# A change to a kernel

A Trainium2 kernel in raw Bass. Each change is traced through the code before it is run; then its result is given, and at the end why.

## The inputs

From the reference program:

~~~python
D_MODEL = 2048
BATCH = 1
SEQ = 256
DEPTH = 2
DEC_BATCH = 8
DEC_SEQ = 8
PAST_LEN = 2048
PAGE_SIZE = 128
N_A_LAYERS = DEPTH // 2
N_B_LAYERS = DEPTH - N_A_LAYERS
CONV_A_WIDTH = 31
FFN_CONV_WIDTH = 3
D_FF = ((8 * D_MODEL // 3 + 255) // 256) * 256
HEAD_DIM = 64
N_HEADS = D_MODEL // HEAD_DIM
N_KV_HEADS = max(1, N_HEADS // 8)
GROUP = N_HEADS // N_KV_HEADS
WINDOW = 128
BLOCK = WINDOW
DN_ALPHA = (2.0 * DEPTH) ** 0.25
DN_BETA = (8.0 * DEPTH) ** -0.25
LN_EPS = 1e-5
NEG_BIG = -1e30
kernel_name = 'yoco_conformer_swa_sink_decoder_step'
_drawn_inputs = setup_inputs
def setup_inputs(seed: int = 0) -> dict:
    key = jax.random.key(seed)
    ks = jax.random.split(key, 32)
    nrm = lambda k, shape, scale: jax.random.normal(k, shape, dtype=jnp.float32) * scale
    D, F, KVW = D_MODEL, D_FF, N_KV_HEADS * HEAD_DIM
    return {
        'x_prompt': nrm(ks[0], (BATCH, SEQ, D), 1.0),
        'x_sample': nrm(ks[1], (DEC_BATCH, DEC_SEQ, D), 1.0),
        'state_conv_a': nrm(ks[2], (N_A_LAYERS, DEC_BATCH, CONV_A_WIDTH - 1, D), 0.5),
        'state_ffn_conv': nrm(ks[3], (DEPTH, DEC_BATCH, FFN_CONV_WIDTH - 1, F), 1.0),
        'cache_k_win': nrm(ks[4], (DEC_BATCH, WINDOW, N_KV_HEADS, HEAD_DIM), 1.0),
        'cache_v_win': nrm(ks[5], (DEC_BATCH, WINDOW, N_KV_HEADS, HEAD_DIM), 1.0),
        'a_w_in': nrm(ks[6], (N_A_LAYERS, D, 2 * D), D ** -0.5),
        'a_b_in': nrm(ks[7], (N_A_LAYERS, 2 * D), 0.02),
        'a_w_dw': nrm(ks[8], (N_A_LAYERS, CONV_A_WIDTH, D), CONV_A_WIDTH ** -0.5),
        'a_b_dw': nrm(ks[9], (N_A_LAYERS, D), 0.02),
        'a_norm_g': 1.0 + nrm(ks[10], (N_A_LAYERS, D), 0.02),
        'a_norm_b': nrm(ks[11], (N_A_LAYERS, D), 0.02),
        'a_w_out': nrm(ks[12], (N_A_LAYERS, D, D), D ** -0.5 * DN_BETA),
        'a_b_out': nrm(ks[13], (N_A_LAYERS, D), 0.02),
        'w_kv': nrm(ks[14], (D, 2 * KVW), D ** -0.5),
        'b_w_q': nrm(ks[15], (N_B_LAYERS, D, N_HEADS * HEAD_DIM), D ** -0.5),
        'b_sinks': nrm(ks[16], (N_B_LAYERS, N_HEADS), 0.5),
        'b_w_o': nrm(ks[17], (N_B_LAYERS, N_HEADS * HEAD_DIM, D), (N_HEADS * HEAD_DIM) ** -0.5 * DN_BETA),
        'f_w_up': nrm(ks[18], (DEPTH, D, 2 * F), D ** -0.5),
        'f_w_dw': nrm(ks[19], (DEPTH, FFN_CONV_WIDTH, F), FFN_CONV_WIDTH ** -0.5),
        'f_b_dw': nrm(ks[20], (DEPTH, F), 0.02),
        'f_w_down': nrm(ks[21], (DEPTH, F, D), F ** -0.5 * DN_BETA),
        'ln_mix_g': 1.0 + nrm(ks[22], (DEPTH, D), 0.02),
        'ln_mix_b': nrm(ks[23], (DEPTH, D), 0.02),
        'ln_ffn_g': 1.0 + nrm(ks[24], (DEPTH, D), 0.02),
        'ln_ffn_b': nrm(ks[25], (DEPTH, D), 0.02),
    }
def setup_inputs(seed=0):
    import zlib
    import numpy as np
    out = dict(_drawn_inputs(seed))
    spreads = {}
    factors = {'a_b_dw': 5.772,
     'a_norm_g': 8.0,
     'a_norm_b': 8.0,
     'a_b_out': 3.623,
     'b_sinks': 4.59,
     'f_b_dw': 8.0}
    for name, (base, spread) in spreads.items():
        noise = np.random.default_rng([zlib.crc32(name.encode()), seed]).standard_normal(out[name].shape)
        drawn = base * np.exp(spread * noise) if base else spread * noise
        out[name] = __import__('jax').numpy.asarray(drawn.astype(out[name].dtype))
    for name, factor in factors.items():
        out[name] = (out[name] * factor).astype(out[name].dtype)
    return out
~~~

## The kernel

This version passes the check below. Parts that the changes do not touch are left out, as marked.

~~~python
from contextlib import ExitStack, nullcontext
from collections import namedtuple
import numpy as np
import concourse.bass as bass
from concourse import mybir
F32 = mybir.dt.float32
F32R = mybir.dt.float32r
ALU = mybir.AluOpType
ACT = mybir.ActivationFunctionType
AXX = mybir.AxisListType.X
P = 128
D = 2048
KD = D // P
SEQ = 256
NB, NQ = 8, 8
NS = NB * NQ
T = SEQ + NS
# ... lines 18 to 20 left out
LAYERS = 2
CW = 31
HIST = CW - 1
FW = 3
SEG = 8
NSEG = T // SEG
PSEG = SEQ // SEG
SEGW = HIST + SEG
HD = 64
NH = 32
WINDOW = 128
SKEYS = WINDOW + NQ
ALPHA = float((2.0 * LAYERS) ** 0.25)
EPS = 1e-5
QSCALE = float(HD ** -0.5)
# ... lines 36 to 40 left out
MASKED = 1e35
TX = T + 2
DEFERRED = 7
# ... lines 44 to 46 left out
GQ = KD // 2
UNITS = 2
ROUNDS = 2 * NB // UNITS
Phase = namedtuple("Phase", "name base groups kt")
def phases():
    out, base = {}, 0
    order = [("w_in", 2 * KD, 8), ("w_out", KD, 8)]
    for l in range(LAYERS):
        if l == 1:
            order += [("w_kv", 4, 8), ("w_q", KD, 8), ("w_o0", KD, 4), ("w_o1", KD, 4)]
        for h in range(2):
            order += [(f"up{l}{h}", 2 * HALF, 8), (f"down{l}{h}", KD, HALF // 2)]
    for name, groups, kt in order:
        out[name] = Phase(name, base, groups, kt)
        base += groups
    return out
PARAMS = [("b_in", (2 * KD, 1)), ("w_dw", (KD, CW)), ("b_dw", (KD, 1)), ("norm_g", (KD, 1)), ("norm_b", (KD, 1)),
# ... lines 64 to 71 stand in the diff
        n = int(np.prod(shape))
        out[name] = (at, n, shape)
        at += n
    return out, at
def trunk_kernel(nc, io):
    ph = phases()
    pcols, n_params = columns(PARAMS)
    ccols, n_consts = columns(CONSTS)
    with ExitStack() as ctx:
        def sb(name, shape, dt=F32):
            return ctx.enter_context(nc.sbuf_tensor(name, shape, dt))
        def sem(name):
            return ctx.enter_context(nc.semaphore(name))
        def bank(name):
# ... lines 86 to 99 left out
        probs_t = rows4[:, :, :].rearrange("p a b -> p (a b)")[:, 0:6 * P]
        ffn_in = sb("ffn_in", [P, KF, NB, FW - 1])
        ffn_out = sb("ffn_out", [P, KF, NB + 1, FW - 1])
        gate_s = sb("gate_s", [P, NB, FW - 1 + NQ])
        with nc.sbuf_tensor("conv_y", [P, KD, T], F32) as conv_y, \
                nc.sbuf_tensor("u_pad", [P, HIST + T], F32) as u_pad, \
                nc.sbuf_tensor("u_seg", [P, NSEG, SEGW], F32) as u_seg, \
                nc.sbuf_tensor("hist", [P, KD, NB, HIST], F32) as hist, \
# ... lines 108 to 114 stand in the diff
                nc.sbuf_tensor("qo", [P, KD, T], F32) as qo, \
                nc.sbuf_tensor("q_st", [P, 2, SEQ], F32) as q_st, \
                nc.sbuf_tensor("q_s", [P, 2, NB, 8, NQ], F32) as q_s, \
                nc.sbuf_tensor("probs", [P, 2, 3, P], F32) as probs, \
                nc.sbuf_tensor("smx", [P, 6, 6], F32) as smx, \
                nc.sbuf_tensor("mrow", [P, T], F32) as mrow:
            pass
        with nc.sbuf_tensor("behind_h", [P, DEFERRED, 2, T], F32R), \
                nc.sbuf_tensor("ux", [P, 2, KD, TX], F32R) as ux:
# ... lines 124 to 128 left out
        acc = [bank("acc0"), bank("acc1")]
        sc = [bank("sc0"), bank("sc1")]
        pt = [bank("pt0"), bank("pt1")]
        ot = bank("ot")
        st = bank("st")
# ... lines 134 to 136 left out
        def const(name):
            a, n, shape = ccols[name]
            v = consts[:, a:a + n]
            return v.rearrange("p (i t) -> p i t", t=shape[1]) if len(shape) == 2 else v
        ident, ones_mean, ones_tile = const("ident"), const("ones_mean"), const("ones_tile")
        v_t = work[:, :, :]
        probs_s = [ffn_out[:, :, :, :].rearrange("p a b c -> p (a b c)")[:, b * UNITS * SKEYS:(b + 1) * UNITS * SKEYS]
                   .rearrange("p (u k) -> p u k", u=UNITS) for b in range(2)]
        work_flat = work[:, :, :].rearrange("p a b -> p (a b)")
        s_probs_t, s_probs_tn = work_flat[:, 0:UNITS * P], work_flat[:, UNITS * P:2 * UNITS * P]
# ... lines 147 to 151 left out
        raw_loaded = [sem(f"raw_loaded{s}") for s in range(4)]
        hi_ready, lo_ready = sem("hi_ready"), sem("lo_ready")
        multiplied = sem("multiplied")
        bank_read = [sem("bank_read0"), sem("bank_read1")]
        x_loaded = [sem(f"x_loaded{b}") for b in range(NBT)]
        tables_loaded = sem("tables_loaded")
        rhs_hi_ready, rhs_ready = sem("rhs_hi_ready"), sem("rhs_ready")
        zero_ready = sem("zero_ready")
        hist_loaded, state_saved, useg_built = sem("hist_loaded"), sem("state_saved"), sem("useg_built")
        prod_ready, parts_joined = sem("prod_ready"), sem("parts_joined")
        products_summed, sum_taken = sem("products_summed"), sem("sum_taken")
        dve_taps, pool_taps, conv0_done = sem("dve_taps"), sem("pool_taps"), sem("conv0_done")
        shift_ready, shift_taken, shifted = sem("shift_ready"), sem("shift_taken"), sem("shifted")
        squared, square_added = sem("squared"), sem("square_added")
        sum_added, sq_added = sem("sum_added"), sem("sq_added")
        mean_taken = sem("mean_taken")
        mean_ready, mean_squared, moments_ready = sem("mean_ready"), sem("mean_squared"), sem("moments_ready")
        var_ready, std_ready, rstd_ready = sem("var_ready"), sem("std_ready"), sem("rstd_ready")
        centered, scaled, applied = sem("centered"), sem("scaled"), sem("applied")
        ffn_in_loaded, ffn_out_saved = sem("ffn_in_loaded"), sem("ffn_out_saved")
        gate_taken, taps_done, gelu_done = sem("gate_taken"), sem("taps_done"), sem("gelu_done")
# ... lines 173 to 178 stand in the diff
        s_scores_ready, s_scores_read, s_step = sem("s_scores_ready"), sem("s_scores_read"), sem("s_step")
        s_exp_done, s_turned, s_taken = sem("s_exp_done"), sem("s_turned"), sem("s_taken")
        s_out_ready, s_out_read = sem("s_out_ready"), sem("s_out_read")
        att_hi_ready, att_ready = sem("att_hi_ready"), sem("att_ready")
        last_applied, y_saved = sem("last_applied"), sem("y_saved")
        ux_hi_ready, ux_ready, rows_ready = sem("ux_hi_ready"), sem("ux_ready"), sem("rows_ready")
        fix_step, gate_fixed = sem("fix_step"), sem("gate_fixed")
        mid_fix, mid_scaled, mid_shifted, mid_applied = (sem(f"mid_{n}") for n in ("fix", "scaled", "shifted", "applied"))
        late_scaled, late_shifted = sem("late_scaled"), sem("late_shifted")
        late_applied, late_hi_ready, late_ready = sem("late_applied"), sem("late_hi_ready"), sem("late_ready")
# ... lines 189 to 195 left out
            return chunk(p, ip, par_, 0) + 2
        def bank_count(p, ip):
            return p.base // 2 + ip + 1
        RHS_X, RHS_CONV = 0, NBT
        ATT = [(slice(0, 2), slice(0, SEQ)), (slice(2, GQ), slice(0, SEQ)), (slice(0, GQ), slice(SEQ, T)),
# ... lines 201 to 206 stand in the diff
        def over_tiles(row, n):
            return bass.AP(row.tensor, row.offset, [row.ap[0], [0, n], [1, T]])
        order = list(ph.values())
        after = {a.name: b for a, b in zip(order, order[1:])}
        block = ctx.enter_context(nc.Block())
        @block.sync
        def _(sp):
            def load(p, ip, par_, wait=True, chunks=(0, 1)):
                for j in chunks:
# ... lines 216 to 219 left out
                    sp.dma_start(w_raw[:, slot, 0:n], io[p.name][2 * ip + par_, :, j * n:(j + 1) * n]
                                 ).then_inc(raw_loaded[slot], 16)
            for p in order:
                first = 0
                if p.base == 0:
                    def load_x(b):
                        lo, hi = BATCHES[b]
                        sp.dma_start(xr[:, lo:hi, :], io["x"][:, lo:hi, :]).then_inc(x_loaded[b], 16)
# ... lines 228 to 238 left out
                    sp.dma_start(params[:, :], io["params"]).then_inc(tables_loaded, 16)
                    sp.dma_start(consts[:, :], io["consts"]).then_inc(tables_loaded, 16)
                    sp.dma_start(hist[:, 0, :, :], io["conv_state"][:, 0]).then_inc(hist_loaded, 16)
                    load(p, 1, 1)
                    sp.dma_start(hist[:, 1:KD, :, :], io["conv_state"][:, 1:KD]).then_inc(hist_loaded, 16)
# ... lines 244 to 246 left out
            for lo, hi in BATCHES[2:]:
# ... lines 248 to 252 left out
                sp.dma_start(io["y"][:, lo:hi, :], xr[:, lo:hi, :]).then_inc(y_saved, 16)
            sp.wait_ge(y_saved, 16 * (NBT - 2))
        @block.gpsimd
        def _(pool):
            def conv_taps(i):
                for n in range(1, POOL_TAPS):
# ... lines 259 to 261 left out
                    pool.tensor_tensor(prods[:, n, :], prods[:, n, :], prods[:, n - 1, :], ALU.add
                                       ).then_inc(pool_taps, 1)
            conv_taps(0)
            pool.dma_start(ffn_in[:, :, :, :], io["ffn_state"][0]).then_inc(ffn_in_loaded, 16)
            pool.dma_start(io["kc_out"], io["k_cache"][:, NQ:WINDOW, :]).then_inc(kv_saved, 16)
            pool.dma_start(io["vc_out"], io["v_cache"][:, NQ:WINDOW, :]).then_inc(kv_saved, 16)
            with pool.Fori(1, KD - 1) as i:
                conv_taps(i)
            pool.wait_ge(h_ready, KF)
# ... lines 271 to 277 stand in the diff
            pool.dma_start(io["k_new"], k_t[:, :, :]).then_inc(kv_saved, 16)
            pool.dma_start(io["v_new"], v_t).then_inc(kv_saved, 16)
            pool.wait_ge(h_ready, 2 * KF)
            pool.dma_start(io["ffn_state_out"][1], ffn_out[:, :, :, :]).then_inc(ffn_out_saved, 16)
            pool.wait_ge(state_saved, 16 * KD)
# ... lines 283 to 285 left out
        def _(pe):
            def project_chunk(p, ip, par_, j, hi, lo, rhs_wait=None, width=T):
                slot = 2 * par_ + j
                if j == 0 and not (p.base == 0 and isinstance(ip, int) and ip == 0):
                    pe.wait_ge(bank_read[par_], bank_count(p, ip) - 1)
                pe.wait_ge(lo_ready, splits(p, ip, par_, j))
                for i in range(p.kt):
# ... lines 293 to 296 left out
                    out = acc[par_][:, 0:width]
# ... lines 298 to 300 left out
                    mm = pe.matmul(out, wl, hi[:, k, 0:width], start=False, stop=last)
                mm.then_inc(multiplied, 1)
# ... lines 303 to 305 left out
            def project_first_pair(p, hi, lo, event):
                for par_ in range(2):
                    if p.base:
                        pe.wait_ge(bank_read[par_], bank_count(p, 0) - 1)
                for b, (first, end) in enumerate(BATCHES):
                    pe.wait_ge(rhs_ready, event + b + 1)
                    for par_ in range(2):
                        for k in range(first, end):
# ... lines 314 to 321 left out
                            mm = pe.matmul(out, wl, hi[:, k, :], start=False, stop=(k == KD - 1))
                            if i == p.kt - 1:
                                n = {(0, 0): 1, (1, 0): 0, (0, 1): 2, (1, 1): 1}[(par_, j)]
                                if n:
                                    mm.then_inc(multiplied, n)
# ... lines 327 to 340 left out
            def find_shift(p, n):
                pe.wait_ge(bank_read[0], bank_count(p, 0))
                pe.matmul(st[:, 0:T], ones_tile, xr[:, 0, :], start=True, stop=True).then_inc(shift_ready, 1)
# ... lines 344 to 359 left out
            def finish_moments(p, n):
                pe.wait_ge(bank_read[1], bank_count(p, p.groups // 2 - 1))
                pe.matmul(st[:, 0:T], ones_mean, xr[:, KD - 1, :], start=False, stop=True).then_inc(mean_ready, 1)
                pe.wait_ge(squared, KD * (n + 1))
                pe.matmul(ot[:, 0:T], ones_mean, work[:, 1, :], start=False, stop=True).then_inc(moments_ready, 1)
            p = ph["w_in"]
            def add_moments(i, between=None):
                first, last = isinstance(i, int) and i == 0, isinstance(i, int) and i == KD - 1
                pe.wait_ge(shifted, i + 1)
                mm = pe.matmul(st[:, 0:T], ones_mean, conv_y[:, i, :], start=first, stop=last)
                if last:
                    mm.then_inc(mean_ready, 1)
# ... lines 372 to 374 left out
                pe.matmul(ot[:, 0:T], ones_mean, work[:, 1, :], start=first, stop=last).then_inc(
# ... lines 376 to 382 left out
            pe.matmul(pt[1][:, 0:T], ones_tile, conv_y[:, 0, :], start=True, stop=True).then_inc(shift_ready, 1)
# ... lines 384 to 390 left out
            def sum_products():
                for n in range(POOL_TAPS):
                    pe.wait_ge(prod_ready, POOL_TAPS * (KD - 1) + n + 1)
                    pe.matmul(pt[0][:, 0:T], ident, prods[:, n, :], start=(n == 0),
# ... lines 395 to 423 left out
            p = ph["w_q"]
            def turn_v():
                pe.wait_ge(bank_read[0], bank_count(ph["w_kv"], 1))
                pe.wait_ge(bank_read[1], bank_count(ph["w_kv"], 1))
                for b in range(2):
# ... lines 429 to 454 stand in the diff
                        tr = pe.transpose(pt[r][:, c * P:(c + 1) * P], probs[:, r, c, :], ident)
                tr.then_inc(probs_turned, 1)
            def weigh_values(pair, par_, a, first=False):
                t = 2 * pair + par_
# ... lines 459 to 511 stand in the diff
                if h is not None:
                    sample_scores(h)
                project_chunk(p, ip, 0, 1, xhx, xlx, width=TX)
                turn_probs(ip - 1, 1)
                weigh_values(ip - 1, 0, a1, first=isinstance(ip, int) and ip == 1)
# ... lines 517 to 521 left out
                turn_probs(ip, 0)
                weigh_values(ip - 1, 1, a1)
                if h is not None:
                    sample_values(h)
                scores(ip, 1, a2)
            project_chunk(p, 0, 0, 0, xhx, xlx, width=TX)
            turn_v()
# ... lines 529 to 535 stand in the diff
                q_pair(ip, 0, 0)
            for ip in range(KD // 4, KD // 2):
                q_pair(ip, 0 if ip == KD // 4 else 1, 1, h=ip - KD // 4)
            last = KD // 2 - 1
            p = ph["w_o0"]
            ah, al = xh[:, 0:GQ, :], xl[:, 0:GQ, :]
            pe.wait_ge(att_ready, 3)
            for g in range(KD):
# ... lines 544 to 549 left out
                if g == 1:
                    turn_probs(last, 1)
# ... lines 552 to 575 left out
        def _(act):
            def split_hi(p, ip, par_, wait=True, chunks=(0, 1)):
                for j in chunks:
                    slot, n = 2 * par_ + j, p.kt * P
                    act.wait_ge(raw_loaded[slot], 16 * bank_count(p, ip))
                    if wait:
                        act.wait_ge(multiplied, chunk(p, ip, par_, j) - 3)
                    act.copy(w_hi[:, slot, 0:n], w_raw[:, slot, 0:n]).then_inc(hi_ready, 1)
# ... lines 584 to 596 left out
            def square(n, k, src, dst):
                act.wait_ge(shifted, KD * n + k + 1)
                act.activation(dst, src, ACT.Square).then_inc(squared, 1)
            def find_std(n):
                act.wait_ge(mean_ready, n + 1)
                act.copy(shift, st[:, 0:T]).then_inc(mean_taken, 1)
# ... lines 603 to 605 left out
                act.activation(rstd, rstd, ACT.Sqrt, bias=const("eps")).then_inc(std_ready, 1)
# ... lines 607 to 615 left out
            def late_affine(l, s):
                lo, hi = LATE[s]
                act.wait_ge(late_shifted, NLATE * l + s + 1)
                for k in range(lo, hi):
                    act.activation(xr[:, k, :], xr[:, k, :], ACT.Identity, bias=par("mix_b")[:, k + KD * l, :],
                                   scale=par("mix_g")[:, k + KD * l, :]).then_inc(late_applied, 1)
                act.wait_ge(late_applied, KD * l + hi)
                act.copy(xh[:, lo:hi, :], xr[:, lo:hi, :]).then_inc(late_hi_ready, 1)
            def norm(n, src, fn, g, b, l, nxt, rhs):
# ... lines 625 to 628 left out
                for bt, (lo, hi) in enumerate(BATCHES):
# ... lines 630 to 632 left out
                    for k in range(lo, hi):
                        act.activation(src[:, k, :], src[:, k, :], fn, bias=par(b)[:, k + KD * l, :],
                                       scale=par(g)[:, k + KD * l, :]).then_inc(applied, 1)
                    if rhs is not None:
                        act.wait_ge(applied, KD * m + hi)
                        act.copy(xh[:, lo:hi, :], src[:, lo:hi, :]).then_inc(rhs_hi_ready, 1)
# ... lines 639 to 641 left out
            for bt, (lo, hi) in enumerate(BATCHES):
                act.wait_ge(x_loaded[bt], 16)
                act.copy(xh[:, lo:hi, :], xr[:, lo:hi, :]).then_inc(rhs_hi_ready, 1)
# ... lines 645 to 659 left out
            def glu(i, end, first=False):
                act.wait_ge(multiplied, group_done(p, i, 0))
                act.activation(work[:, 0, :], acc[0][:, 0:T], ACT.Sigmoid, bias=par("b_in")[:, i + KD, :]
                               ).then_inc(bank_read[0], 1)
# ... lines 664 to 666 left out
                act.wait_ge(bank_read[1], bank_count(p, i))
# ... lines 668 to 702 left out
            act.copy(prods[:, POOL_TAPS - 1, :], pt[0][:, 0:T]).then_inc(sum_taken, 1)
# ... lines 704 to 710 left out
            def residual(p, n):
# ... lines 712 to 728 left out
                def body(ip, end):
# ... lines 730 to 736 left out
                    else:
# ... lines 738 to 740 left out
                        act.wait_ge(bank_read[1], bank_count(p, ip))
# ... lines 742 to 750 left out
            def ffn(l):
# ... lines 752 to 757 left out
                for h in range(2):
                    p = ph[f"up{l}{h}"]
                    def body(i, end, early=False, fixed=False):
# ... lines 761 to 769 left out
                        act.activation(work[:, 0, :], acc[0][:, 0:T], ACT.Identity, bias=par("f_b_dw")[:, tile, :],
                                       scale=taps[:, 2:3])
# ... lines 772 to 776 left out
                        act.wait_ge(bank_read[0], bank_count(p, i))
                        act.activation(work[:, 0, :], work[:, 0, :], ACT.Gelu).then_inc(gelu_done, 1)
                        act.wait_ge(bank_read[1], bank_count(p, i))
                        act.copy(hh[:, i, :], work[:, 1, :]).then_inc(h_hi_ready, 1)
# ... lines 781 to 793 left out
            def mid_affine(s):
                lo, hi = MID[s]
                act.wait_ge(mid_shifted, s + 1)
                for k in range(lo, hi):
                    act.activation(xr[:, k, :], xr[:, k, :], ACT.Identity, bias=par("ffn_b")[:, k, :],
                                   scale=par("ffn_g")[:, k, :]).then_inc(mid_applied, 1)
# ... lines 800 to 806 left out
            p = ph["w_q"]
            def take_probs(pair, par_):
                t = 2 * pair + par_
# ... lines 810 to 812 left out
                act.copy(probs_t[:, 0:3 * P], pt[0][:, 0:3 * P])
                act.copy(probs_t[:, 3 * P:6 * P], pt[1][:, 0:3 * P]).then_inc(probs_taken, 1)
            def exponentials(pair, par_, a):
                t = 2 * pair + par_
# ... lines 817 to 825 left out
            def sample_exponentials(h):
                a = s_units(h)[0]
                act.wait_ge(s_step, 6 * h + 2)
                for u in range(UNITS):
                    act.activation(probs_s[h % 2][:, u, :], probs_s[h % 2][:, u, :], ACT.Exp, bias=s_negmax[:, u:u + 1],
                                   accum_out=s_rowsum[:, u:u + 1])
                act.activation(s_sinkexp, s_negmax, ACT.Exp, bias=par("sinks_s")[:, a, :]).then_inc(s_exp_done, 1)
            def sample_take_probs(h):
                act.wait_ge(s_turned, h + 1)
                if h == 0:
                    act.wait_ge(kv_saved, 64)
# ... lines 837 to 843 stand in the diff
            def q_pair(ip, a, h=None, end=False):
                nxt = (after[p.name], 0) if end else (p, ip + 1)
                if h is not None:
                    sample_exponentials(h)
                split_hi(*nxt, 0)
# ... lines 849 to 852 left out
                if end:
                    act.wait_ge(multiplied, chunk(p, ip, 1, 0) + 1)
                    act.wait_ge(out_read, GQ)
                    att_hi(0)
                    att_hi(1)
                split_hi(*nxt, 1)
                take_probs(ip, 0)
                if end:
                    act.wait_ge(s_out_read, NB)
                    att_hi(2)
# ... lines 863 to 873 stand in the diff
            with act.Fori(1, KD // 4) as ip:
                q_pair(ip, 0)
            for ip in range(KD // 4, KD // 2):
                q_pair(ip, 1, h=ip - KD // 4, end=(ip == KD // 2 - 1))
            last = KD // 2 - 1
            p = ph["w_o0"]
            for g in range(KD):
# ... lines 881 to 897 left out
                if g == 11:
                    act.wait_ge(s_out_read, 2 * NB)
# ... lines 900 to 905 left out
            norm(4, xr, ACT.Identity, "ffn_g", "ffn_b", 1, None, None)
        @block.vector
        def _(dve):
# ... lines 909 to 932 left out
            def find_rstd(n):
                dve.wait_ge(moments_ready, n + 1)
                dve.wait_ge(mean_squared, n + 1)
                dve.tensor_tensor(rstd, ot[:, 0:T], work[:, 0, :], ALU.subtract).then_inc(var_ready, 1)
# ... lines 937 to 942 left out
            def unscaled_lo(n, k):
                hi, lo, name, l = unscaled[n]
                dve.wait_ge(ux_hi_ready, (KD + 2) * (n - 1) + 2 + k + 1)
                dve.scalar_tensor_tensor(lo[:, k, 0:T], xr[:, k, :], par(name + "_g")[:, k + KD * l, :],
                                         hi[:, k, 0:T].bitcast(F32), ALU.mult, ALU.subtract).then_inc(ux_ready, 1)
# ... lines 948 to 965 left out
            def fix_gate(l, i):
# ... lines 967 to 969 left out
                dve.tensor_tensor(work[:, 1, :], acc[0][:, 0:T], rstd, ALU.mult).then_inc(fix_step, 1)
# ... lines 971 to 976 left out
            def fix_value(l, i):
                steps = 4 * (DEFERRED * l + i)
                dve.tensor_tensor(work[:, 1, :], acc[1][:, 0:T], rstd, ALU.mult).then_inc(fix_step, 1)
# ... lines 980 to 983 left out
            def norm(n, src, nxt, rhs):
# ... lines 985 to 993 left out
                dve.tensor_tensor(rstd, ot[:, 0:T], work[:, 0, :], ALU.subtract).then_inc(var_ready, 1)
# ... lines 995 to 999 left out
                def scale(bt):
                    lo, hi = BATCHES[bt]
                    dve.wait_ge(centered, NBT * m + bt + 1)
                    dve.tensor_tensor(src[:, lo:hi, :], src[:, lo:hi, :], over_tiles(rstd, hi - lo),
                                      ALU.mult).then_inc(scaled, 1)
# ... lines 1005 to 1019 left out
                if rhs is None:
                    lo, hi = BATCHES[-1]
                    dve.wait_ge(scaled, NBT * (m + 1))
                    for k in range(lo, hi):
                        at = k + KD * (LAYERS - 1)
# ... lines 1025 to 1045 left out
            def conv_taps(i, first=False):
# ... lines 1047 to 1059 left out
                for tap in range(2, DVE_TAPS):
                    dst = sums[tap % 2]
# ... lines 1062 to 1101 left out
            def residual(p, scale, n, side_by_side=True):
# ... lines 1103 to 1125 left out
                def body(ip, end):
                    for par_ in range(2):
# ... lines 1128 to 1149 left out
                        dve.tensor_tensor(acc_sq, acc_sq, work[:, 1, :], ALU.add).then_inc(sq_added, 1)
# ... lines 1151 to 1165 left out
            def ffn(l, n_norm, rhs):
# ... lines 1167 to 1170 left out
                for h in range(2):
                    p = ph[f"up{l}{h}"]
                    def body(i, end, early=False, fixed=False):
# ... lines 1174 to 1183 left out
                        dve.scalar_tensor_tensor(gy[:, 1:SEQ], acc[0][:, 0:SEQ - 1], taps[:, 1:2], gy[:, 1:SEQ],
                                                 ALU.mult, ALU.add).then_inc(taps_done, 1)
                        dve.scalar_tensor_tensor(gy_s, gate_s[:, :, 1:1 + NQ], taps[:, 1:2], gy_s,
                                                 ALU.mult, ALU.add).then_inc(taps_done, 1)
                        dve.wait_ge(taps_done, 3 * tile + 1)
                        dve.scalar_tensor_tensor(gy[:, 2:SEQ], acc[0][:, 0:SEQ - 2], taps[:, 0:1], gy[:, 2:SEQ],
                                                 ALU.mult, ALU.add).then_inc(taps_done, 1)
                        dve.wait_ge(taps_done, 3 * tile + 2)
                        dve.scalar_tensor_tensor(gy_s, gate_s[:, :, 0:NQ], taps[:, 0:1], gy_s,
                                                 ALU.mult, ALU.add).then_inc(bank_read[0], 1)
# ... lines 1194 to 1200 left out
                        if fixed:
                            dve.scalar_tensor_tensor(work[:, 1, :], acc[1][:, 0:T], acc[1][:, T + 1:T + 2], gy,
                                                     ALU.add, ALU.mult).then_inc(bank_read[1], 1)
                        else:
                            dve.tensor_tensor(work[:, 1, :], gy, acc[1][:, 0:T], ALU.mult).then_inc(bank_read[1], 1)
# ... lines 1206 to 1223 left out
            def fix_bank(par_, steps):
                dve.tensor_tensor(acc[par_][:, 0:T], acc[par_][:, 0:T], rstd, ALU.mult).then_inc(mid_fix, 1)
                dve.wait_ge(mid_fix, steps + 1)
                dve.scalar_tensor_tensor(acc[par_][:, 0:T], mrow[:, :], acc[par_][:, T:T + 1], acc[par_][:, 0:T],
                                         ALU.mult, ALU.add).then_inc(mid_fix, 1)
# ... lines 1229 to 1236 left out
            for ip, dst in enumerate([k_t, v_t]):
                for par_ in range(2):
                    dve.wait_ge(multiplied, group_done(p, ip, par_))
                    fix_bank(par_, 2 * (2 * ip + par_))
                    dve.tensor_scalar(dst[:, par_, :], acc[par_][:, 0:T], acc[par_][:, T + 1:T + 2], None, ALU.add
                                      ).then_inc(bank_read[par_], 1)
# ... lines 1243 to 1246 left out
            def softmax_max(pair, par_, a):
# ... lines 1248 to 1250 left out
                dist = const("dist").rearrange("p a b -> p (a b)")
                for r in range(2):
                    dve.wait_ge(scores_ready, 2 * t + r + 1)
                    dve.scalar_tensor_tensor(probs[:, r, :, :].rearrange("p a b -> p (a b)"), dist,
                                             const("negslope")[:, 8 * a + 8 * r + t, :], sc[r][:, 0:3 * P],
                                             ALU.mult, ALU.add).then_inc(scores_read, 1)
# ... lines 1257 to 1263 left out
                for r in range(2):
                    dve.tensor_scalar(negmax[:, 2 * r:2 * r + 2], rm[:, r, 0:2], par("sinks")[:, 8 * a + 8 * r + t, :],
                                      -1.0, ALU.max, ALU.mult).then_inc(softmax_step, 1)
            def softmax_divide(pair, par_):
                t = 2 * pair + par_
                dve.wait_ge(exp_done, t + 1)
                dve.tensor_tensor(denom, rowsum, sinkexp, ALU.add).then_inc(softmax_step, 1)
# ... lines 1271 to 1273 left out
                for r in range(2):
                    dve.tensor_scalar(probs[:, r, 0, :], probs[:, r, 0, :], rdenom[:, 2 * r:2 * r + 1], None,
                                      ALU.mult).then_inc(softmax_step, 1)
                    dve.tensor_scalar(probs[:, r, 1:3, :], probs[:, r, 1:3, :], rdenom[:, 2 * r + 1:2 * r + 2], None,
                                      ALU.mult).then_inc(softmax_step, 1)
            def take_out(pair, par_):
                t = 2 * pair + par_
                dve.wait_ge(out_ready, t + 1)
                dve.tensor_copy(qo[:, t, 0:SEQ], ot[:, 0:SEQ]).then_inc(out_read, 1)
            def take_q(ip, par_, a):
# ... lines 1284 to 1290 stand in the diff
            def sample_max(h):
                a = s_units(h)[0]
                pr = probs_s[h % 2]
                if h == 0:
                    dve.wait_ge(ffn_out_saved, 16)
                elif h > 1:
# ... lines 1297 to 1303 stand in the diff
                dve.tensor_reduce(s_negmax, pr, AXX, ALU.max).then_inc(s_step, 1)
                dve.wait_ge(s_step, 6 * h + 1)
                dve.tensor_scalar(s_negmax, s_negmax, par("sinks_s")[:, a, :], -1.0, ALU.max, ALU.mult
                                  ).then_inc(s_step, 1)
            def sample_divide(h):
                pr = probs_s[h % 2]
                dve.wait_ge(s_exp_done, h + 1)
                dve.tensor_tensor(s_denom, s_rowsum, s_sinkexp, ALU.add).then_inc(s_step, 1)
                dve.wait_ge(s_step, 6 * h + 3)
                dve.reciprocal(s_rdenom, s_denom).then_inc(s_step, 1)
                dve.wait_ge(s_step, 6 * h + 4)
                for u in range(UNITS):
                    dve.tensor_scalar(pr[:, u, :], pr[:, u, :], s_rdenom[:, u:u + 1], None, ALU.mult
                                      ).then_inc(s_step, 1)
# ... lines 1318 to 1327 stand in the diff
                dve.tensor_tensor(xl[:, tiles, cols], qo[:, tiles, cols], xh[:, tiles, cols], ALU.subtract
                                  ).then_inc(att_ready, 1)
            def q_pair(ip, a, h=None, end=False, start=False):
                nxt = (after[p.name], 0) if end else (p, ip + 1)
                if h is not None:
# ... lines 1333 to 1397 left out
_OUT = {
    "y": (P, KD, T),
    "conv_state_out": (P, KD, NB + 1, HIST),
    "ffn_state_out": (LAYERS, P, KF, NB + 1, FW - 1),
    "k_new": (P, 2, T),
    "v_new": (P, 2, T),
    "kc_out": (NB, WINDOW - NQ, 4 * HD),
    "vc_out": (NB, WINDOW - NQ, 4 * HD),
# ... lines 1406 to 1409 left out
def _feature_tiles(v):
    v = v.reshape(v.shape[:-1] + (v.shape[-1] // P, P))
    return np.moveaxis(np.moveaxis(v, -1, 0), -1, 1)
def _pack(table, values):
    cols = []
    for name, shape in table:
        v = np.asarray(values[name], np.float32)
        cols.append(np.broadcast_to(v, (P,) + v.shape[1:]).reshape(P, -1))
    return np.concatenate(cols, axis=1)
def _constants():
    row = np.arange(P, dtype=np.float32)[:, None]
    col = np.arange(P, dtype=np.float32)[None, :]
    own = np.where(row >= col, row - col, MASKED)
    before = np.where(col >= row, WINDOW + row - col, MASKED)
# ... lines 1424 to 1435 stand in the diff
    import concourse.bacc as _bacc
    from concourse.bass_utils import run_bass_kernel_spmd as _run
    a = {k: np.asarray(v) for k, v in inputs.items()}
    tokens = np.concatenate([a["x_prompt"].reshape(SEQ, D), a["x_sample"].reshape(NS, D)])
    wq = a["b_w_q"][0].reshape(D, 2, 2, 8, HD).transpose(0, 1, 3, 2, 4).reshape(D, D)
    wo = a["b_w_o"][0].reshape(2, 2, 8, HD, D).transpose(0, 2, 1, 3, 4).reshape(D, D)
# ... lines 1442 to 1445 left out
    arrays["w_kv"], arrays["w_q"] = _stream(a["w_kv"]), _stream(wq)
    arrays["w_o0"], arrays["w_o1"] = _stream(wo[:D // 2]), _stream(wo[D // 2:])
    for l in range(LAYERS):
        up = _stream(a["f_w_up"][l]).reshape(2, KF, P, D)
        for h in range(2):
            part = slice(h * HALF, (h + 1) * HALF)
# ... lines 1452 to 1454 left out
    arrays["ffn_state"] = np.stack([_feature_tiles(s) for s in a["state_ffn_conv"]])
    kc = a["cache_k_win"].reshape(NB, WINDOW, 2, P)
    arrays["k_cache_t"] = kc.transpose(3, 2, 0, 1)
    arrays["k_cache"] = a["cache_k_win"].reshape(NB, WINDOW, 4 * HD)
    arrays["v_cache"] = a["cache_v_win"].reshape(NB, WINDOW, 4 * HD)
    def per_layer(v):
        v = np.stack([_feature_tiles(x) for x in v], axis=1)
        return v.reshape(P, -1, 1)
    sinks = a["b_sinks"][0]
    arrays["params"] = _pack(PARAMS, {
# ... lines 1465 to 1467 left out
        "f_w_dw": np.concatenate([_feature_tiles(x) for x in a["f_w_dw"]], axis=1),
# ... lines 1469 to 1475 left out
    io, feed = {}, {}
    for name, v in arrays.items():
        v = np.ascontiguousarray(v)
        feed[f"in_{name}"] = v
        io[name] = nc.dram_tensor(f"in_{name}", v.shape, F32, kind="ExternalInput").ap()
    for name, shape in _OUT.items():
        io[name] = nc.dram_tensor(f"out_{name}", shape, F32, kind="ExternalOutput").ap()
# ... lines 1483 to 1491 left out
    new = [tokens_of(o["k_new"]), tokens_of(o["v_new"])]
# ... lines 1493 to 1497 left out
~~~

## The check

Each version is built for the chip and then run in the instruction-level simulator with its race detector on. The run must end, and the outputs must be finite and agree with the reference within bounds. A version can fail by a data race, a semaphore race, a deadlock, NaN or inf, wrong values, a read of memory that it has not written, or a refusal by the build. The simulator fills memory that was never written with NaN and refuses most reads of bytes that still belong to an earlier tile.

## Change 1, to the kernel above

~~~diff
--- before.py
+++ after.py
@@ -64,8 +64,8 @@
           ("b_out", (KD, 1)), ("f_w_dw", (LAYERS * KF, FW)), ("f_b_dw", (LAYERS * KF, 1)),
           ("mix_g", (LAYERS * KD, 1)), ("mix_b", (LAYERS * KD, 1)), ("ffn_g", (LAYERS * KD, 1)),
           ("ffn_b", (LAYERS * KD, 1)), ("sinks", (NH, 1)), ("sinks_s", (2, 1))]
-CONSTS = [("ident", (P,)), ("ones_mean", (P,)), ("ones_tile", (P,)), ("dist", (3, P)), ("dist_s", (SKEYS,)),
-          ("negslope", (NH, 1)), ("negslope_s", (2, 1)), ("eps", (1,))]
+CONSTS = [("ident", (P,)), ("ones_mean", (P,)), ("ones_tile", (P,)), ("dist", (3, P)), ("dist_s", (SKEYS + WINDOW,)),
+          ("negslope", (NH, 1)), ("negslope_s", (2, 1)), ("eps", (1,)), ("own_rows", (UNITS,))]
 def columns(table):
     at, out = 0, {}
     for name, shape in table:
@@ -108,7 +108,7 @@
                 nc.sbuf_tensor("prods", [P, POOL_TAPS, T], F32) as prods:
             pass
         with nc.sbuf_tensor("k_t", [P, 2, T], F32) as k_t, \
-                nc.sbuf_tensor("kc_t", [P, 2, NB, WINDOW], F32) as kc_t, \
+                nc.sbuf_tensor("kc_t", [P, 2, NB, SKEYS], F32) as kc_t, \
                 nc.sbuf_tensor("v_c", [P, NB, 4 * HD], F32) as v_c, \
                 nc.sbuf_tensor("v_p", [P, 2, 4 * HD], F32) as v_p, \
                 nc.sbuf_tensor("v_n", [P, NB, 4 * HD], F32) as v_n, \
@@ -173,6 +173,7 @@
         h_hi_ready, h_ready = sem("h_hi_ready"), sem("h_ready")
         cache_loaded, kv_saved = sem("cache_loaded"), sem("kv_saved")
         v_transposed, v_taken = sem("v_transposed"), sem("v_taken")
+        new_keys_placed, q_ready = sem("new_keys_placed"), sem("q_ready")
         scores_ready, scores_read, softmax_step = sem("scores_ready"), sem("scores_read"), sem("softmax_step")
         exp_done, probs_turned, probs_taken = sem("exp_done"), sem("probs_turned"), sem("probs_taken")
         out_ready, out_read = sem("out_ready"), sem("out_read")
@@ -201,6 +202,12 @@
                (slice(GQ, KD), slice(0, T))]
         def s_bank(h):
             return sc[0] if h > ROUNDS // 2 and h % 2 else st
+        def cached(u):
+            return slice(NQ * u, NQ * u + WINDOW)
+        def new_keys(u):
+            return slice(WINDOW * (1 - u), WINDOW * (1 - u) + NQ)
+        def own(v):
+            return v.rearrange("p a (i u) k -> p a i u k", u=UNITS)
         def s_units(h):
             a, first = h // (ROUNDS // 2), UNITS * (h % (ROUNDS // 2))
             return a, [first + u for u in range(UNITS)]
@@ -271,7 +278,9 @@
             pool.dma_start(io["ffn_state_out"][0], ffn_out[:, :, :, :]).then_inc(ffn_out_saved, 16)
             pool.dma_start(ffn_in[:, :, :, :], io["ffn_state"][1]).then_inc(ffn_in_loaded, 16)
             pool.wait_ge(multiplied, 2 * ph["w_kv"].base)
-            pool.dma_start(kc_t[:, :, :, :], io["k_cache_t"]).then_inc(cache_loaded, 16)
+            for u in range(UNITS):
+                pool.dma_start(own(kc_t[:, :, :, :])[:, :, :, u, cached(u)], own(io["k_cache_t"])[:, :, :, u, :]
+                               ).then_inc(cache_loaded, 16)
             pool.dma_start(v_c[:, :, :], io["v_cache"].rearrange("n k c -> k n c")).then_inc(cache_loaded, 16)
             pool.wait_ge(bank_read[0], bank_count(ph["w_kv"], 1))
             pool.wait_ge(bank_read[1], bank_count(ph["w_kv"], 1))
@@ -429,26 +438,27 @@
                     for a in range(2):
                         pe.transpose(pt[0][:, b * 256 + a * P:b * 256 + (a + 1) * P],
                                      v_t[:, a, b * P:(b + 1) * P], ident)
-                for n in range(NB):
-                    dst = [sc[0], sc[1], pt[1], ot][n // 2]
+                rows = UNITS * NQ
+                for m in range(NB // UNITS):
+                    dst, at = [pt[1], ot][m // 2], (m % 2) * 256
                     for a in range(2):
-                        tr = pe.transpose(dst[0:NQ, (n % 2) * 256 + a * P:(n % 2) * 256 + (a + 1) * P],
-                                          v_t[:, a, SEQ + n * NQ:SEQ + (n + 1) * NQ], ident)
+                        tr = pe.transpose(dst[0:rows, at + a * P:at + (a + 1) * P],
+                                          v_t[:, a, SEQ + m * rows:SEQ + (m + 1) * rows], ident)
                 tr.then_inc(v_transposed, 1)
             def scores(pair, par_, a, first=False):
                 t = 2 * pair + par_
-                pe.wait_ge(bank_read[par_], bank_count(p, pair))
-                if first:
-                    pe.wait_ge(v_taken, 1)
-                else:
+                pe.wait_ge(q_ready, t + 1)
+                if not first:
                     pe.wait_ge(scores_read, 2 * t)
                 for r in range(2):
                     rows = slice(HD * r, HD * r + HD)
                     pe.matmul(sc[r][:, 0:P], q_st[rows, par_, 0:P], k_t[rows, a, 0:P], start=True, stop=True)
                     pe.matmul(sc[r][:, P:3 * P], q_st[rows, par_, P:2 * P], k_t[rows, a, 0:2 * P],
                               start=True, stop=True).then_inc(scores_ready, 1)
-            def turn_probs(pair, par_):
+            def turn_probs(pair, par_, first=False):
                 t = 2 * pair + par_
+                if first:
+                    pe.wait_ge(v_taken, 1)
                 pe.wait_ge(softmax_step, 10 * t + 10)
                 for r in range(2):
                     for c in range(3):
@@ -459,53 +469,48 @@
                 pe.wait_ge(probs_taken, t + 1)
                 if not first:
                     pe.wait_ge(out_read, t)
+                rows = [slice(HD * r, HD * r + HD) for r in range(2)]
+                head = [slice((2 * a + r) * HD, (2 * a + r + 1) * HD) for r in range(2)]
                 for r in range(2):
-                    rows, head = slice(HD * r, HD * r + HD), slice((2 * a + r) * HD, (2 * a + r + 1) * HD)
-                    pr = [probs_t[:, (3 * r + c) * P:(3 * r + c + 1) * P] for c in range(3)]
-                    pe.matmul(ot[rows, 0:P], v_p[:, 0, head], pr[0], start=True, stop=True)
-                    pe.matmul(ot[rows, P:2 * P], v_p[:, 0, head], pr[1], start=True, stop=False)
-                    mm = pe.matmul(ot[rows, P:2 * P], v_p[:, 1, head], pr[2], start=False, stop=True)
+                    pe.matmul(ot[rows[r], 0:2 * P], v_p[:, 0, head[r]], probs_t[:, 3 * r * P:(3 * r + 2) * P],
+                              start=True, stop=False)
+                for r in range(2):
+                    mm = pe.matmul(ot[rows[r], P:2 * P], v_p[:, 1, head[r]], probs_t[:, (3 * r + 2) * P:(3 * r + 3) * P],
+                                   start=False, stop=True)
                 mm.then_inc(out_ready, 1)
             def sample_scores(h):
                 a, batch = s_units(h)
                 bank = s_bank(h)
                 if h == 0:
-                    pe.wait_ge(cache_loaded, 32)
+                    pe.wait_ge(cache_loaded, 48)
+                    pe.wait_ge(new_keys_placed, UNITS)
                 if h == GQ // 2 + 1:
                     pe.wait_ge(scores_read, 2 * KD)
                 elif h:
                     pe.wait_ge(s_out_read, UNITS * (h if h <= GQ // 2 else h - 1))
                 for u, n in enumerate(batch):
-                    new = slice(SEQ + n * NQ, SEQ + (n + 1) * NQ)
                     for half in range(2):
                         rows = slice(HD * half, HD * half + HD)
                         q = q_s[rows, a, n, :, :].rearrange("p g q -> p (g q)")
-                        pe.matmul(bank[rows, u * SKEYS:u * SKEYS + WINDOW], q, kc_t[rows, a, n, :],
-                                  start=True, stop=True)
-                        mm = pe.matmul(bank[rows, u * SKEYS + WINDOW:(u + 1) * SKEYS], q, k_t[rows, a, new],
+                        mm = pe.matmul(bank[rows, u * SKEYS:(u + 1) * SKEYS], q, kc_t[rows, a, n, :],
                                        start=True, stop=True)
                 mm.then_inc(s_scores_ready, 1)
             def sample_turn(h):
                 bank = s_bank(h)
                 pe.wait_ge(s_step, 6 * h + 6)
                 for u in range(UNITS):
-                    pe.transpose(bank[:, u * P:(u + 1) * P], probs_s[h % 2][:, u, 0:WINDOW], ident)
-                    tr = pe.transpose(bank[0:NQ, (UNITS + u) * P:(UNITS + u + 1) * P],
-                                      probs_s[h % 2][:, u, WINDOW:SKEYS], ident)
-                tr.then_inc(s_turned, 1)
+                    pe.transpose(bank[:, u * P:(u + 1) * P], probs_s[h % 2][:, u, cached(u)], ident)
+                both = probs_s[h % 2].rearrange("p u k -> p (u k)")[:, WINDOW:WINDOW + UNITS * NQ]
+                pe.transpose(bank[0:UNITS * NQ, UNITS * P:(UNITS + 1) * P], both, ident).then_inc(s_turned, 1)
             def sample_values(h):
                 a, batch = s_units(h)
                 bank = s_bank(h)
                 pe.wait_ge(s_taken, h + 1)
+                heads, new = slice(2 * a * HD, 2 * (a + 1) * HD), slice(0, UNITS * NQ)
                 for u, n in enumerate(batch):
-                    for half in range(2):
-                        rows = slice(HD * half, HD * half + HD)
-                        head = slice((2 * a + half) * HD, (2 * a + half + 1) * HD)
-                        cols = slice(u * P + HD * half, u * P + HD * half + HD)
-                        pe.matmul(bank[rows, u * HD:(u + 1) * HD], v_c[:, n, head], s_probs_t[:, cols],
-                                  start=True, stop=False)
-                        mm = pe.matmul(bank[rows, u * HD:(u + 1) * HD], v_n[0:NQ, n, head], s_probs_tn[0:NQ, cols],
-                                       start=False, stop=True)
+                    out = bank[:, u * P:(u + 1) * P]
+                    pe.matmul(out, v_c[:, n, heads], s_probs_t[:, u * P:(u + 1) * P], start=True, stop=False)
+                    mm = pe.matmul(out, v_n[new, n, heads], s_probs_tn[new, 0:P], start=False, stop=True)
                 mm.then_inc(s_out_ready, 1)
             def q_pair(ip, a1, a2, h=None):
                 project_chunk(p, ip, 0, 0, xhx, xlx, width=TX)
@@ -529,7 +534,7 @@
             project_chunk(p, 0, 0, 1, xhx, xlx, width=TX)
             scores(0, 0, 0, first=True)
             project_group(p, 0, 1, xhx, xlx, width=TX)
-            turn_probs(0, 0)
+            turn_probs(0, 0, first=True)
             scores(0, 1, 0)
             q_pair(1, 0, 0)
             with pe.Fori(2, KD // 4) as ip:
@@ -837,7 +842,8 @@
                 else:
                     act.wait_ge(s_out_ready, h)
                 act.copy(s_probs_t, s_bank(h)[:, 0:UNITS * P])
-                act.copy(s_probs_tn[0:NQ, :], s_bank(h)[0:NQ, UNITS * P:2 * UNITS * P]).then_inc(s_taken, 1)
+                new = slice(0, UNITS * NQ)
+                act.copy(s_probs_tn[new, 0:P], s_bank(h)[new, UNITS * P:(UNITS + 1) * P]).then_inc(s_taken, 1)
             def att_hi(b):
                 tiles, cols = ATT[b]
                 act.copy(xh[:, tiles, cols], qo[:, tiles, cols]).then_inc(att_hi_ready, 1)
@@ -863,11 +869,19 @@
                 exponentials(ip, 1, a)
             act.wait_ge(v_transposed, 1)
             act.copy(v_p[:, :, :], pt[0][:, :].rearrange("p (b c) -> p b c", b=2))
-            for n2, src in enumerate([sc[0], sc[1], pt[1], ot]):
-                cp = act.copy(v_n[0:NQ, 2 * n2:2 * n2 + 2, :], src[0:NQ, :].rearrange("p (b c) -> p b c", b=2))
+            new = slice(0, UNITS * NQ)
+            own_n = v_n[:, :, :].rearrange("p (d i u) c -> p d i u c", i=2, u=UNITS)
+            for d, src in enumerate([pt[1], ot]):
+                for u in range(UNITS):
+                    cp = act.activation(own_n[new, d, :, u, :], src[new, :].rearrange("p (i c) -> p i c", i=2),
+                                        ACT.Identity, scale=const("own_rows")[new, u:u + 1])
             cp.then_inc(v_taken, 1)
             split_hi(p, 1, 0)
             exponentials(0, 0, 0)
+            for u in range(UNITS):
+                act.copy(own(kc_t[:, :, :, :])[:, :, :, u, new_keys(u)],
+                         own(k_t[:, :, SEQ:T].rearrange("p a (n q) -> p a n q", q=NQ))[:, :, :, u, :]
+                         ).then_inc(new_keys_placed, 1)
             split_hi(p, 1, 1)
             take_probs(0, 0)
             exponentials(0, 1, 0)
@@ -1284,7 +1298,8 @@
                 dve.wait_ge(multiplied, group_done(p, ip, par_))
                 fix_bank(par_, 2 * (4 + 2 * ip + par_))
                 c2 = acc[par_][:, T + 1:T + 2]
-                dve.tensor_scalar(q_st[:, par_, :], acc[par_][:, 0:SEQ], c2, QSCALE, ALU.add, ALU.mult)
+                dve.tensor_scalar(q_st[:, par_, :], acc[par_][:, 0:SEQ], c2, QSCALE, ALU.add, ALU.mult
+                                  ).then_inc(q_ready, 1)
                 dve.tensor_scalar(q_s[:, a, :, 2 * ip + par_ - 8 * a, :],
                                   acc[par_][:, SEQ:T].rearrange("p (n q) -> p n q", q=NQ), c2, QSCALE,
                                   ALU.add, ALU.mult).then_inc(bank_read[par_], 1)
@@ -1297,7 +1312,8 @@
                     dve.wait_ge(s_turned, h - 1)
                 dve.wait_ge(s_scores_ready, h + 1)
                 for u in range(UNITS):
-                    dve.scalar_tensor_tensor(pr[:, u, :], const("dist_s"), const("negslope_s")[:, a, :],
+                    dve.scalar_tensor_tensor(pr[:, u, :], const("dist_s")[:, u * WINDOW:u * WINDOW + SKEYS],
+                                             const("negslope_s")[:, a, :],
                                              s_bank(h)[:, u * SKEYS:(u + 1) * SKEYS], ALU.mult, ALU.add
                                              ).then_inc(s_scores_read, 1)
                 dve.wait_ge(s_scores_read, UNITS * (h + 1))
@@ -1318,10 +1334,14 @@
             def sample_take_out(h):
                 a, batch = s_units(h)
                 dve.wait_ge(s_out_ready, h + 1)
-                for u, n in enumerate(batch):
-                    dve.tensor_copy(qo[:, GQ * a:GQ * (a + 1), SEQ + n * NQ:SEQ + (n + 1) * NQ],
-                                    s_bank(h)[:, u * HD:(u + 1) * HD].rearrange("p (t q) -> p t q", q=NQ)
-                                    ).then_inc(s_out_read, 1)
+                for half in range(2):
+                    rows = slice(HD * half, HD * half + HD)
+                    for u, n in enumerate(batch):
+                        at = u * P + HD * half
+                        cp = dve.tensor_copy(qo[rows, GQ * a:GQ * (a + 1), SEQ + n * NQ:SEQ + (n + 1) * NQ],
+                                             s_bank(h)[rows, at:at + HD].rearrange("p (t q) -> p t q", q=NQ))
+                        if half == 1:
+                            cp.then_inc(s_out_read, 1)
             def att_lo(b):
                 tiles, cols = ATT[b]
                 dve.wait_ge(att_hi_ready, b + 1)
@@ -1424,12 +1444,14 @@
     q = (np.arange(P) % NQ).astype(np.float32)[:, None]
     key = np.arange(SKEYS, dtype=np.float32)[None, :]
     d = WINDOW + q - key
+    dist_s = np.where((d >= 0) & (d <= WINDOW), d, MASKED)
     slopes = np.float32(2.0) ** (np.float32(-8.0) * np.arange(1, NH + 1, dtype=np.float32) / np.float32(NH))
     return {
         "ident": np.eye(P), "ones_mean": np.full((P, P), 1.0 / D),
         "ones_tile": np.full((P, P), 1.0 / P), "dist": np.stack([own, before, own], axis=1),
-        "dist_s": np.where((d >= 0) & (d <= WINDOW), d, MASKED),
+        "dist_s": np.concatenate([dist_s, dist_s[:, 0:WINDOW]], axis=1),
         "eps": np.full((P, 1), EPS), "negslope": -slopes[None, :, None],
+        "own_rows": (np.arange(P)[:, None] // NQ == np.arange(UNITS)[None, :]),
         "negslope_s": -np.repeat(slopes.reshape(2, 2 * 8), NQ, axis=1).T[:, :, None],
     }
 def kernel(**inputs):
~~~

### Trace

1. Hunks in order.
 - CONSTS: `dist_s` grows from 136 to 264 columns; `own_rows` (2) is new.
 - `kc_t`: last dim grows from 128 to 136, 512 B more per partition.
 - Semaphores `new_keys_placed` and `q_ready`; helpers `cached`, `new_keys`, `own`.
 - Pool: the key cache load becomes two DMAs on `cache_loaded`.
 - PE `turn_v`: two batches per transpose, into `pt[1]` and `ot` only.
 - PE `scores`: waits on `q_ready`; the `v_taken` wait moves to `turn_probs`.
 - PE `weigh_values`: two matmuls per head instead of three.
 - PE `sample_scores`, `sample_turn`, `sample_values`: wider operands.
 - ACT: `s_probs_tn`, masked `v_n`, and new keys copied into `kc_t`.
 - DVE: `q_ready` on the `q_st` write, a `dist_s` window, and `sample_take_out` by halves.
 - Host: tables.

2. Key layout. `cached(0)`=0:128 and `new_keys(0)`=128:136; `cached(1)`=8:136 and `new_keys(1)`=0:8. Each pair tiles 0:136 exactly. For n=2i+u, the DMA writes [128][2][4][128] and ACT writes [128][2][4][8], on disjoint bytes. `cache_loaded` totals 2·16+16=48, which `pe.wait_ge(cache_loaded, 48)` needs in full. `new_keys_placed` reaches 2, matching `UNITS`. The ACT source `k_t` is finished: `turn_v` waited both `bank_read` counts of `w_kv` ip 1, and ACT waited `v_transposed`. Every byte of `kc_t` has a writer before its read.

3. Distance table. u=0 takes columns 0:136. u=1 takes 128:264: the eight new-key distances, then distances 0..127. That matches the layout and ends exactly at 264. `own_rows` is (128,2), cast to float32 in `_pack`. Closed.

4. SBUF space. The attention group is k_t 2560, kc_t 8704, v_c 8192, v_p 2048, v_n 8192, qo 20480, q_st 2048, q_s 4096, probs 3072, smx 144, mrow 1280: 60,816 B against 60,304 before. Tables add 520 B. The persistent tensors are partly left out, so no whole total can be formed.

5. New values. For m=0..3, `dst` is `pt[1]` for m=0,1 and `ot` for m=2,3, offset 0 or 256, rows u·8+q. `own_n` splits n as (d i u), with d=m//2 and i=m%2. The scale is 1 on rows 8u..8u+7 and 0 on the other eight of the sixteen, whose PSUM data is written and finite. `v_n[0:16, n]` therefore has eight live rows and eight zeros. m=3 gives n=6,7 at `ot` columns 256:512: correct.

6. Sample round h=0. Scores fill columns 0:136 and 136:272. `both` is flat columns 128:144: unit 0's 128:136 and unit 1's 0:8. The transpose gives 16 rows in 256:384, and ACT copies `[0:16, 0:128]`. In `sample_values` u=1, `s_probs_tn` rows 0..7 meet zero rows of `v_n`, and rows 8..15 are live. The output is 128×128; `sample_take_out` reads only the blocks whose partition half equals the column half, at u·128+64·half. `s_out_read` rises 2 per round, 16 after eight, so the waits on `NB` and `2 * NB` still fit.

7. Does a second `start=True` destroy a sum? In `sample_values`, unit 0 finishes both matmuls before unit 1 starts. In `weigh_values`, r=0 and r=1 starts are interleaved, but on partitions 0:64 and 64:128. The Trainium skill's PSUM page says the clear covers only the quadrants written, so r=1's start leaves r=0's bits. Columns 0:128 never see a `stop=True`; that page calls `last_mm` without effect on hardware. Sums are v_p0·(c0,c1), then v_p1·c2, as before.

8. Moved `v_taken`. `scores(0,0)` writes `sc[0]` and `sc[1]`, which `turn_v` no longer uses, so that wait is not needed there. `pt[1]` is next overwritten by `turn_probs(0, 0, first=True)`, after `v_taken`; `ot` later still. `k_t` is earlier on DVE than `q_ready`. Closed.

9. Removed wait in `scores`: `pe.wait_ge(bank_read[par_], bank_count(p, pair))`. In `take_q` that increment hangs on the second DVE instruction, the write of `q_s`. The new `q_ready` hangs on the first, the write of `q_st`. For `scores` itself t+1 is right: it reads `q_st`. But the old wait also ordered `q_s` before later PE reads. Who orders `q_s` now?

10. First sample round. The last pair with a=0 is ip=3, par 1, t=7, writing `q_s[:, 0, :, 7, :]` and then incrementing `bank_read[1]`. PE ends `q_pair(3)` with `scores(3, 1, ...)`, which passes at `q_ready` ≥ 8, before that `q_s` write need even have started. Next comes `q_pair(4, 0, 1, h=0)`: `project_chunk(p, 4, 0, 0)`, then at once `sample_scores(0)`. It reads `q_s[rows, 0, n, :, :]`, all eight g, including g=7.

11. Candidate closing lines.
 - `project_chunk(p, 4, 0, 0)` waits `bank_read[0]` ≥ `bank_count(p,4)-1`. That is parity 0 of ip 3, incremented by `take_q(3, 0)`, before `take_q(3, 1)`.
 - `cache_loaded` and `new_keys_placed` are from the start of the phase.
 - h=0 has no `s_out_read` wait; `scores_read` ≥ 14 in `scores(3,1)` belongs to t=6.
 - `bank_read[1]` is next waited in the parity 1 chunk, after `sample_scores(0)`.
 - `lo_ready` ≥ `splits(p, 4, 0, 0)` remains. Its producer and place in DVE's `q_pair` are left out. ACT issues `split_hi(*nxt, 0)` early in `q_pair`, ahead of `split_hi(*nxt, 1)`, and the `w_hi` slot is free once (3,0,0) is multiplied. That split can be made well before parity 1 is projected, so no printed line makes this wait cover the `q_s` write.

12. Is the distance in time a guard? One chunk of matmuls stands between the two, and the DVE write is short, so values would likely be right. No semaphore states the order, however, and a race detector looks for that. Before the change, `bank_read[1]` ≥ `bank_count(p,3)` gave it.

13. Later rounds. h=1..3 read a=0 again, after the `bank_read[1]` wait of the parity 1 chunk in `q_pair(4)`. The a=1 rounds run in the `w_o0` phase, whose lines are partly left out.

14. Weighing. The index maps, masks, bank use and counts all close. The one open access is `q_s` group 7, written by `take_q(3, 1)` and read by `sample_scores(0)`, whose only ordering wait was replaced by a signal fired one instruction too early. A hidden placement of the low split after that `take_q` could still order it. The forecast is a data race on `q_s`.

Verdict before the run: it fails with a data race (chance of passing: 42 in 100).

### Result

The version failed with a data race.

~~~text
RaceCondition: Single-core race (core 0)
READ(q_s) without proper synchronization with prior op WRITE(q_s) which is DVE instruction #1372, but this READ is only synchronized with DVE instructions through #1371.
Prior Instruction I-10323 : DVE TensorScalarPtr out=[dt.float32@q_s_set:R[DVE_tmp_10321][[1024, 128], [64, 8], [1, 8]]] in=[dt.float32@acc1_set+256:[[512, 128], [1, 64]], dt.float32@acc1_set+321:[[512, 128], [1, 1]], 0.125] op0=AluOpType.add reverse0=False op1=AluOpType.mult reverse1=False apply_transpose=False is_tensor_scalar_addr=False is_scalar_tensor_tensor=False is_tensor_tensor_scan=False negate_second_output=False  update:S[bank_read1]++1
Current Instruction I-3749 :  PE Matmult wait:S[new_keys_placed]>=2 out=[dt.float32@st_set:[[512, 64], [1, 136]]] in=[dt.float32@kc_t_set:[[2176, 64], [1, 136]], dt.float32@q_s_set:[[1024, 64], [1, 64]]] start_tensor_calc=True stop_tensor_calc=True tile_size=(64, 64) tile_position=(0, 0) 
~~~

## Trying a fix

Steps 9 to 11 found it: DVE #1372 is the last `q_s` write, updating `bank_read1`, but the PE Matmult into `st_set` is ordered only through #1371. The repair restores that wait in `sample_scores`, once per half `a`, leaving `scores` on `q_ready`.

~~~diff
--- before.py
+++ after.py
@@ -485,4 +485,6 @@
                     pe.wait_ge(cache_loaded, 48)
                     pe.wait_ge(new_keys_placed, UNITS)
+                if h % (ROUNDS // 2) == 0:
+                    pe.wait_ge(bank_read[1], bank_count(ph["w_q"], (a + 1) * (KD // 4) - 1))
                 if h == GQ // 2 + 1:
                     pe.wait_ge(scores_read, 2 * KD)
~~~

Round 0 waits for the increment of pair 3 and round 4 for that of pair 7, each attached to the last `q_s` write its half needs. Deadlock looks excluded: `scores` has already seen `q_ready` from the instruction just before each write. No semaphore or space is added. The remaining risk is a second fault that this race hid, likely in the new value layout or the split `sample_take_out`, though the trace's counts there hold. Chance of passing: 85 in 100.

The patched version passed the check.

The run confirms that the added waits order `q_s` before the sample rounds; the patched version was not run on a chip. The h=0 wait cures the reported fault; `scores` keeps its earlier `q_ready`. The place of round 4 in the `w_o0` phase is in left-out lines and no run tested the h=4 wait alone, so its need is unproven. The words "the last `q_s` write" for DVE #1372 hold only for a=0: pairs 4 to 7 write `q_s[:, 1, ...]` later.

## Why change 1 failed

The deciding rule is that an access on one engine to bytes that another engine writes needs a wait, or a chain of waits, covering that write; a signal on the instruction before it does not cover it. The rule comes from the message, and the Trainium skill's architecture page calls unsynchronised concurrent access a real hazard. Before the change, the `bank_read[par_]` wait in `scores` protected the later read. A chip could read stale `q_s`; that was not run.

The trace in hindsight. The forecast was right. Steps 9, 10 and 11 hold and decided it. Step 11 left open whether `lo_ready`, whose DVE producer is left out, covered the write; the message settles that against it. Step 12's remark that values would likely be right remains not run. Step 13 left the a=1 rounds open on omitted lines; the patched version adds a wait there, which does not prove one was missing. Step 4 could form no whole space total; both versions reached a result in the simulator without a refusal over space.

To carry over. When a consumer's wait moves to a semaphore fired by an earlier instruction of the producer, list every buffer access that the old increment covered and find, for each later access that the old wait ordered after it, a wait or a chain of waits that still covers it.
